# A change to a kernel

A Trainium2 kernel in raw Bass for eight cores. Each change is traced through the code before it is run; then its result is given, and at the end why.

## The reference

~~~python
import math
import jax, jax.numpy as jnp
from jax import lax
import numpy as np
D_MODEL = 1024
BATCH = 16
SEQ = 2048
DEPTH = 1
MIX_WIDTH = D_MODEL
ATTN_WIDTH = D_MODEL // 2
SGU_WIDTH = MIX_WIDTH - ATTN_WIDTH
HEAD_DIM = 64
N_HEADS = ATTN_WIDTH // HEAD_DIM
N_KV = 2
GQ = N_HEADS // N_KV
KV_WIDTH = N_KV * HEAD_DIM
WINDOW = 128
BLK = 128
SGU_GROUPS = 8
SGU_GROUP_DIM = SGU_WIDTH // SGU_GROUPS
CHUNK = 128
D_FF = ((8 * D_MODEL // 3) + 127) // 128 * 128
CONV_WIDTH = 3
PLE_DIM = 256
IN_WIDTH = ATTN_WIDTH + 2 * KV_WIDTH + 2 * SGU_WIDTH
RMS_EPS = 1e-6
LN_EPS = 1e-5
NEG_INF = -1e30
kernel_name = "hymba_style_swa_sgu_convffn_ple_encoder"
def rmsnorm(x, g):
    xf = x.astype(jnp.float32)
    y = xf * lax.rsqrt(jnp.mean(xf * xf, axis=-1, keepdims=True) + RMS_EPS)
    return (y * g.astype(jnp.float32)).astype(x.dtype)
def layernorm(x, g, b):
    xf = x.astype(jnp.float32)
    mu = jnp.mean(xf, axis=-1, keepdims=True)
    var = jnp.mean(jnp.square(xf - mu), axis=-1, keepdims=True)
    y = (xf - mu) * lax.rsqrt(var + LN_EPS)
    return (y * g.astype(jnp.float32) + b.astype(jnp.float32)).astype(x.dtype)
def alibi_slopes(n_heads):
    return jnp.exp2(-8.0 * jnp.arange(1, n_heads + 1, dtype=jnp.float32) / n_heads)
def band_blocks(t, nb):
    b = t.shape[0]
    tp = jnp.pad(t, ((0, 0), (BLK, BLK), (0, 0), (0, 0)))
    tp = tp.reshape(b, nb + 2, BLK, t.shape[2], t.shape[3])
    return jnp.concatenate([tp[:, :-2], tp[:, 1:-1], tp[:, 2:]], axis=2)
def windowed_gqa(q, k, v, sink):
    b, s = q.shape[0], q.shape[1]
    nb = s // BLK
    qb = q.reshape(b, nb, BLK, N_KV, GQ, HEAD_DIM)
    kb = band_blocks(k, nb)
    vb = band_blocks(v, nb)
    scores = jnp.einsum('bnqkgd,bnskd->bnkgqs', qb, kb).astype(jnp.float32)
    scores = scores * (HEAD_DIM ** -0.5)
    qi = jnp.arange(BLK)[:, None]
    kj = jnp.arange(3 * BLK)[None, :]
    dist = jnp.abs(qi + BLK - kj)
    key_pos = jnp.arange(nb)[:, None] * BLK - BLK + jnp.arange(3 * BLK)[None, :]
    valid = (dist <= WINDOW)[None] & ((key_pos >= 0) & (key_pos < s))[:, None, :]
    slopes = alibi_slopes(N_HEADS).reshape(N_KV, GQ)
    bias = -slopes[:, :, None, None] * dist.astype(jnp.float32)
    scores = jnp.where(valid[None, :, None, None], scores + bias[None, None], NEG_INF)
    sink_l = sink.astype(jnp.float32).reshape(N_KV, GQ)[None, None, :, :, None, None]
    m = jnp.maximum(jnp.max(scores, axis=-1, keepdims=True), sink_l)
    e = jnp.exp(scores - m)
    denom = jnp.sum(e, axis=-1, keepdims=True) + jnp.exp(sink_l - m)
    probs = (e / denom).astype(v.dtype)
    o = jnp.einsum('bnkgqs,bnskd->bnqkgd', probs, vb)
    return o.reshape(b, s, N_HEADS * HEAD_DIM)
def chunked_sgu(zu, zv, ln_g, ln_b, w_s, b_s):
    b, s = zu.shape[0], zu.shape[1]
    nc = s // CHUNK
    u = jax.nn.gelu(zu, approximate=True)
    vv = layernorm(jax.nn.gelu(zv, approximate=True), ln_g, ln_b)
    vv = vv.reshape(b, nc, CHUNK, SGU_GROUPS, SGU_GROUP_DIM)
    mixed = jnp.einsum('hts,bnshc->bnthc', w_s, vv) + b_s.T[None, None, :, :, None]
    return u * mixed.reshape(b, s, SGU_WIDTH)
def dwconv3_centred(h, w, bias):
    hp = jnp.pad(h, ((0, 0), (1, 1), (0, 0)))
    return hp[:, :-2] * w[0] + hp[:, 1:-1] * w[1] + hp[:, 2:] * w[2] + bias
def setup_inputs(seed: int = 0) -> dict:
    key = jax.random.key(seed)
    ks = jax.random.split(key, 24)
    f32 = jnp.float32
    nrm = lambda k, shape, scale: jax.random.normal(k, shape, f32) * scale
    gain = lambda k, shape: 1.0 + 0.02 * jax.random.normal(k, shape, f32)
    return {
        "x": jax.random.normal(ks[0], (BATCH, SEQ, D_MODEL), f32),
        "p": jax.random.normal(ks[1], (DEPTH, BATCH, SEQ, PLE_DIM), f32),
        "g_mix": gain(ks[2], (DEPTH, D_MODEL)),
        "w_in": nrm(ks[3], (DEPTH, D_MODEL, IN_WIDTH), D_MODEL ** -0.5),
        "attn_sink": nrm(ks[4], (DEPTH, N_HEADS), 0.5),
        "sgu_ln_g": gain(ks[5], (DEPTH, SGU_WIDTH)),
        "sgu_ln_b": nrm(ks[6], (DEPTH, SGU_WIDTH), 0.02),
        "sgu_w": nrm(ks[7], (DEPTH, SGU_GROUPS, CHUNK, CHUNK), CHUNK ** -0.5),
        "sgu_b": 1.0 + nrm(ks[8], (DEPTH, SGU_GROUPS, CHUNK), 0.02),
        "g_attn_out": gain(ks[9], (DEPTH, ATTN_WIDTH)),
        "g_sgu_out": gain(ks[10], (DEPTH, SGU_WIDTH)),
        "w_out": nrm(ks[11], (DEPTH, MIX_WIDTH, D_MODEL), MIX_WIDTH ** -0.5),
        "g_ffn": gain(ks[12], (DEPTH, D_MODEL)),
        "w_up": nrm(ks[13], (DEPTH, D_MODEL, 2 * D_FF), D_MODEL ** -0.5),
        "conv_w": nrm(ks[14], (DEPTH, CONV_WIDTH, D_FF), CONV_WIDTH ** -0.5),
        "conv_b": nrm(ks[15], (DEPTH, D_FF), 0.02),
        "w_down": nrm(ks[16], (DEPTH, D_FF, D_MODEL), D_FF ** -0.5),
        "g_ple": gain(ks[17], (DEPTH, D_MODEL)),
        "w_ple_gate": nrm(ks[18], (DEPTH, D_MODEL, D_MODEL), D_MODEL ** -0.5),
        "w_ple_proj": nrm(ks[19], (DEPTH, PLE_DIM, D_MODEL), PLE_DIM ** -0.5),
        "g_final": gain(ks[20], (D_MODEL,)),
    }
def reference(x, p, g_mix, w_in, attn_sink, sgu_ln_g, sgu_ln_b, sgu_w, sgu_b,
              g_attn_out, g_sgu_out, w_out, g_ffn, w_up, conv_w, conv_b, w_down,
              g_ple, w_ple_gate, w_ple_proj, g_final):
    b, s, _ = x.shape
    h = x
    splits = [ATTN_WIDTH, ATTN_WIDTH + KV_WIDTH, ATTN_WIDTH + 2 * KV_WIDTH,
              ATTN_WIDTH + 2 * KV_WIDTH + SGU_WIDTH]
    for i in range(DEPTH):
        a = rmsnorm(h, g_mix[i])
        z = a @ w_in[i]
        q, k, v, zu, zv = jnp.split(z, splits, axis=-1)
        q = q.reshape(b, s, N_HEADS, HEAD_DIM)
        k = k.reshape(b, s, N_KV, HEAD_DIM)
        v = v.reshape(b, s, N_KV, HEAD_DIM)
        attn_o = windowed_gqa(q, k, v, attn_sink[i])
        sgu_o = chunked_sgu(zu, zv, sgu_ln_g[i], sgu_ln_b[i], sgu_w[i], sgu_b[i])
        merged = jnp.concatenate([rmsnorm(attn_o, g_attn_out[i]),
                                  rmsnorm(sgu_o, g_sgu_out[i])], axis=-1)
        h = h + merged @ w_out[i]
        c = rmsnorm(h, g_ffn[i])
        gate, val = jnp.split(c @ w_up[i], 2, axis=-1)
        gate = dwconv3_centred(gate, conv_w[i], conv_b[i])
        h = h + (jax.nn.gelu(gate, approximate=True) * val) @ w_down[i]
        pg = jax.nn.sigmoid(rmsnorm(h, g_ple[i]) @ w_ple_gate[i])
        h = h + (p[i] @ w_ple_proj[i]) * pg
    return rmsnorm(h, g_final)
~~~

## The kernel

This version passes the check below. Parts that the changes do not touch are left out, as marked.

~~~python
import numpy as np
import concourse.bass as bass
import concourse.mybir as mybir
from concourse.bass_utils import run_bass_kernel_spmd
dt = mybir.dt
AF = mybir.ActivationFunctionType
ALU = mybir.AluOpType
F32, BF16 = dt.float32, dt.bfloat16
ESZ = {dt.float32: 4, dt.bfloat16: 2, dt.uint8: 1, dt.int32: 4, dt.uint32: 4,
       dt.float16: 2, dt.uint16: 2, dt.int16: 2}
GRAN = 64
SCRATCH = 4096
SB_BYTES = 219 * 1024
NLANE = 8
class Op:
    __slots__ = ("src", "idx", "issuer", "emit", "waits", "signals", "clock", "inc", "what")
class Sched:
# ... lines 18 to 38 left out
        self.psum = nc.alloc_psum_tensor("ps", [128, 8, 512], dt.float32)
        self.ps_rr = 0
        self.n_waits = 0
    def sb_view(self, off, shape, dtype):
        n = int(np.prod(shape))
        nb = n * ESZ[dtype]
        assert off % ESZ[dtype] == 0 and off + nb <= SB_BYTES, (off, nb)
        v = self.big[:, off:off + nb].bitcast(dtype)
        if len(shape) == 2:
            v = v.rearrange("p (a b) -> p a b", a=shape[0])
        elif len(shape) == 3:
            v = v.rearrange("p (a b c) -> p a b c", a=shape[0], b=shape[1])
        return v
    def ps_pair(self):
        b = 2 * (self.ps_rr % 4)
        self.ps_rr += 1
        return b
    def ps_bank(self, b, dtype=dt.float32):
# ... lines 57 to 76 left out
    def _record(self, src, issuer, emit, reads, writes, inc, deps=(), what=None):
        op = Op()
        op.src, op.issuer, op.emit, op.inc = src, issuer, emit, inc
# ... lines 80 to 84 left out
        wg = [self._granules(ap) for ap in writes]
        wg = wg + [g for g in rg if g[0]]
        rg = [g for g in rg if not g[0]]
        for (ps, a, b) in rg:
            np.maximum(need, self.sbW[a:b].max(axis=0), out=need)
        for (ps, a, b) in wg:
# ... lines 91 to 103 left out
        for s in np.nonzero(need > know)[0]:
# ... lines 105 to 107 left out
            waits.append((sname, int(need[s])))
# ... lines 109 to 114 left out
        for (ps, a, b) in rg:
            self.sbR[a:b, si] = op.idx
        for (ps, a, b) in wg:
# ... lines 118 to 126 left out
    def dma(self, q, out, in_, after=(), deps=(), **kw):
        lane = self.lanes[q][self.lane_rr[q] % NLANE]
        self.lane_rr[q] += 1
        reads = ([in_] if "DRam" not in type(in_.tensor).__name__ else []) + list(after)
        writes = [out] if "DRam" not in type(out.tensor).__name__ else []
        op = self._record(lane, q, lambda e: e.dma_start(out=out, in_=in_, **kw), reads, writes, 16, deps=deps, what=("dma", (out, in_), {}))
        op.signals = True
        return op
    def emit_all(self, final_wait_ops=()):
# ... lines 136 to 147 left out
        with ExitStack() as st:
            sems = {s: st.enter_context(nc.semaphore(f"s_{s}")) for s in used}
            block = st.enter_context(nc.Block())
            def run(ename):
                def body(e):
                    for o in self.stream[ename]:
# ... lines 154 to 156 left out
                        if o.signals:
                            ins.then_inc(sems[o.src], o.inc)
                    if ename == "sp":
                        for o in final_wait_ops:
                            e.wait_ge(sems[o.src], cnt[o.src][o.idx])
# ... lines 162 to 167 left out
class Ring:
    def __init__(self, views):
        self.v = views
        self.i = 0
    def next(self):
        r = self.v[self.i % len(self.v)]
        self.i += 1
        return r
D = 1024
SEQ = 2048
NSEQ = 2
NTOK = NSEQ * SEQ
NBLK = NTOK // 128
NPAIR = NBLK // 2
SB = SEQ // 128
DFF = 2816
NFC = 22
PW = 256
UPG = [(0, 4), (4, 4), (8, 4), (12, 4), (16, 3), (19, 3)]
RMS_EPS = 1e-6
LN_EPS = 1e-5
CK, CV, CZ = 512, 640, 768
WIN_COLS = 1792
def build_nc():
    nc = bass.Bass("TRN2", target_bir_lowering=False, dynamic_dma_scratch_size=SCRATCH)
# ... lines 193 to 206 stand in the diff
    ind_d = din("ind16", [16, 512])
    wsT_d = din("wsT", [128, 8 * 128])
    dtab_d = din("dtab", [128, 3 * 128])
    ident_d = din("ident", [128, 128])
    sink_d = din("sink", [8])
    lng_d = din("lng", [512])
    lnb_d = din("lnb", [512])
# ... lines 214 to 220 stand in the diff
        return S.op(eng, lambda e: getattr(e, fname)(*args, **kw), reads=r, writes=w, what=(fname, args, kw))
    def alloc(shape, dtype, align=64):
        n = int(np.prod(shape)) * ESZ[dtype]
        off = (top[0] + align - 1) // align * align
        top[0] = off + n
        assert top[0] <= SB_BYTES, f"SBUF overflow {top[0]}"
        return S.sb_view(off, shape, dtype)
    W_OFF = 0
    U_OFF = 45056
    Y_OFF = U_OFF + 19 * 4096
    G_OFF = U_OFF + 22 * 4096
    C_OFF = G_OFF + 20480
    wina = S.sb_view(W_OFF, [8, CZ], BF16)
    winb = S.sb_view(W_OFF + 8 * CZ * 2, [8, 1024], BF16)
    wout = S.sb_view(W_OFF + 8 * WIN_COLS * 2, [8, D], BF16)
    dn = S.sb_view(W_OFF, [NFC, D], BF16)
    upgs, upvs = [], []
    for (c0, G) in UPG:
        o = U_OFF + c0 * 4096
        upgs.append(S.sb_view(o, [8, G * 128], BF16))
        upvs.append(S.sb_view(o + 8 * G * 128 * 2, [8, G * 128], BF16))
    wg = S.sb_view(G_OFF, [8, D], BF16)
    wp = S.sb_view(G_OFF + 16384, [2, D], BF16)
    top[0] = C_OFF
    ident = alloc([128], BF16)
    gvec = alloc([32], F32)
    convp = alloc([NFC, 4], F32)
    nhalf = alloc([16], F32)
# ... lines 249 to 289 stand in the diff
        I("pool", "tensor_tensor", dst, t, nhalf[:, 0:k], ALU.pow, r=[t, nhalf], w=[dst])
    def ps(b, k=1):
        return S.psum[:, b:b + k, :].rearrange("p a b -> p (a b)")
    def scale_rows(wv, gcol):
# ... lines 294 to 335 stand in the diff
        pend.append((count[0] + k, fn))
    def flush(limit):
        while True:
            due = [p for p in pend if p[0] <= limit]
            if not due:
                return
            for p in due:
                pend.remove(p)
                p[1]()
    def job(fn, *a):
        flush(count[0])
# ... lines 347 to 369 stand in the diff
    for va in va_r:
        I("dve", "memset", va[:, :, :, 64:65], 1.0, w=[va])
    I("act", "activation", expsink[:, :], sinkb[:, :], AF.Exp, r=[sinkb], w=[expsink])
    for j in range(3):
# ... lines 374 to 400 stand in the diff
        b = S.ps_pair()
        pk, pv = ps(b), ps(b + 1)
        xT = xT_r[i % 2]
# ... lines 404 to 410 stand in the diff
            ts = slice(bb * 128, (bb + 1) * 128)
# ... lines 412 to 418 stand in the diff
              rs[:, bb:bb + 1], None, ALU.mult, r=[pv, rs], w=[va[:, bb, :, :]])
    qslot = {}
    def Q(i, half):
        if half == 0:
            qslot[i] = S.ps_pair()
        b = qslot[i]
        pq = ps(b + half)
        xT = xT_r[i % 2]
        for cc in range(2):
            c = 2 * half + cc
            for k in range(8):
                I("pe", "matmul", pq[:, cc * PW:(cc + 1) * PW], wina[:, k, c * 128:(c + 1) * 128], xT[:, k, :], start=(k == 0), stop=(k == 7),
                  r=[wina[:, k, c * 128:(c + 1) * 128], xT[:, k, :]], w=[pq])
# ... lines 432 to 465 stand in the diff
            g, c = h // 4, h % 4
# ... lines 467 to 474 stand in the diff
        den, rden = st[:, 0:8], st[:, 8:16]
        den4 = den.rearrange("p (g h) -> p g h", g=2)
# ... lines 477 to 487 stand in the diff
        st = stat_ring.next()
        def sq():
            I("act", "activation", dst[:, :], src[:, :], AF.Square, accum_out=st[:, 0:1], r=[src], w=[st[:, 0:1], dst])
            pool_rstd(st[:, 1:2], st[:, 0:1], 512, RMS_EPS)
            I("pool", "tensor_scalar", dst[:, :], src[:, :], st[:, 1:2], 1.0, ALU.mult, ALU.mult, r=[src, st[:, 1:2]], w=[dst])
        later(2, sq)
    gv_of, nn_of = {}, {}
    def UVZ(n):
        i, bb = n // 2, n % 2
        b = S.ps_pair()
        xT, ts = xblk(i, bb)
        for half in range(2):
            c0 = half * 512
            for k in range(8):
                I("pe", "matmul", ps(b + half), xT[:, k, ts], winb[:, k, c0:c0 + 512], start=(k == 0), stop=(k == 7),
                  r=[xT[:, k, ts], winb[:, k, c0:c0 + 512]], w=[ps(b + half)])
        gvu = gvu_r.next()
        gv_of[n] = gvu
        rs = rsx_r[i % 4][:, bb:bb + 1]
        I("act", "activation", gvu[:, :], ps(b, 2), AF.Gelu_apprx_tanh, scale=rs, r=[ps(b, 2), rs], w=[gvu])
        st = stat_ring.next()
# ... lines 509 to 515 stand in the diff
            I("dve", "bn_stats", bst, gv, r=[gv], w=[bst])
            I("dve", "bn_aggr", mv, bst, r=[bst], w=[mv])
            pool_rstd(rln, mv[:, 1:2], 1, LN_EPS)
            I("dve", "scalar_tensor_tensor", t2[:, :], gv, mv[:, 0:1], lng_bc[:, :], ALU.subtract, ALU.mult,
              r=[gv, mv, lng_bc], w=[t2])
        def bfn():
            I("dve", "scalar_tensor_tensor", nn[:, :], t2[:, :], rln, lnb_bc[:, :], ALU.mult, ALU.add,
              r=[t2, rln, lnb_bc], w=[nn])
        later(1, a)
        later(2 if bb == 0 else 4, bfn)
    def MIX(n):
        i, bb = n // 2, n % 2
        psb = ps(S.ps_pair())
        nn = nn_of.pop(n)
        for hh in range(8):
            cs = slice(hh * 64, (hh + 1) * 64)
            I("pe", "matmul", psb[:, cs], wsT[:, hh, :], nn[:, cs], start=(hh == 0), stop=False, skip_group_check=True,
              r=[wsT[:, hh, :], nn[:, cs]], w=[psb])
# ... lines 534 to 540 stand in the diff
    def transp(src, dst, b, c0):
        pb = ps(b).bitcast(BF16)
        for c in range(len(src)):
            s = src[c]
            I("pe", "transpose", pb[:, (c0 + c) * 128:(c0 + c + 1) * 128], s, ident[:, :], r=[s, ident], w=[ps(b)])
        return pb
    def T(n):
        b = S.ps_pair()
        aos, sgs = aos_of.pop(n), sgs_r[n % 2]
        src = [aos[:, c * 128:(c + 1) * 128] for c in range(4)] + [sgs[:, c * 128:(c + 1) * 128] for c in range(4)]
        pb = transp(src, None, b, 0)
        mT = mT_r.next()
        mT_of[n] = mT
        I("dve", "tensor_copy", mT[:, :, :], pb.rearrange("p (c t) -> p c t", c=8), r=[ps(b)], w=[mT])
    st_of = {}
    def OUT(n):
        b = S.ps_pair()
        mT = mT_of.pop(n)
        for half in range(2):
            hs = slice(half * 512, (half + 1) * 512)
# ... lines 561 to 582 stand in the diff
    def norm_to(src, dst, dstw):
        st = stat_ring.next()
        I("act", "activation", dst[:, :], src[:, :], AF.Square, accum_out=st[:, 0:1], r=[src], w=[st[:, 0:1], dst])
        pool_rstd(st[:, 1:2], st[:, 0:1], D, RMS_EPS)
        I("pool", "tensor_scalar", dst[:, :], src[:, :], st[:, 1:2], 1.0, ALU.mult, ALU.mult, r=[src, st[:, 1:2]], w=[dst])
    def prepA(b):
        hA = hA_r.next()
        S.dma("sp", hA[:, :], h_d[b * 128:(b + 1) * 128, :], deps=[st_of[b]])
        cb = cb_r.next()
        cb_of[b] = cb
        later(2, lambda: norm_to(hA, cb, None))
    def prepT(b):
        w, bb = b // 2, b % 2
        cb = cb_of.pop(b)
        p = S.ps_pair()
        pb = transp([cb[:, c * 128:(c + 1) * 128] for c in range(8)], None, p, 0)
        cT = cT_r[w % 2]
        o = 1 + bb * 128
        I("act", "activation", cT[:, :, o:o + 128], pb.rearrange("p (c t) -> p c t", c=8), AF.Copy, r=[ps(p)], w=[cT[:, :, o:o + 128]])
        oth = cT_r[(w + 1) % 2]
        if bb == 0:
            if w % WPS == 0:
                I("dve", "memset", cT[:, :, 0:1], 0.0, w=[cT[:, :, 0:1]])
            else:
                I("dve", "tensor_copy", cT[:, :, 0:1], oth[:, :, PW:PW + 1], r=[oth[:, :, PW:PW + 1]], w=[cT[:, :, 0:1]])
                I("dve", "tensor_copy", oth[:, :, PW + 1:PW + 2], cT[:, :, 1:2], r=[cT[:, :, 1:2]], w=[oth[:, :, PW + 1:PW + 2]])
        elif w % WPS == WPS - 1:
            I("dve", "memset", cT[:, :, PW + 1:PW + 2], 0.0, w=[cT[:, :, PW + 1:PW + 2]])
    tail_u = [None]
    def U(w, ci):
        gi = max(g for g in range(6) if UPG[g][0] <= ci)
# ... lines 614 to 643 left out
    def load_hR(b):
        assert len(live) < 4
        live.append(b)
        hR = hR_r.next()
        hR_of[b] = hR
        S.dma("sp", hR[:, :], h_d[b * 128:(b + 1) * 128, :], deps=[st_of[b]])
    def DN(b, half):
        bb = b % 2
        if half == 0:
            dslot[b] = S.ps_pair()
        p = dslot[b]
        hs = slice(half * 512, (half + 1) * 512)
        for ci in range(NFC):
            u = uT[:, ci, bb * 128:(bb + 1) * 128]
            I("pe", "matmul", ps(p + half), u, dn[:, ci, hs], start=(ci == 0), stop=(ci == NFC - 1),
              r=[u, dn[:, ci, hs]], w=[ps(p + half)])
        if half == 1:
            hR = hR_of[b]
# ... lines 662 to 669 stand in the diff
        norm_to(hR_of[b], db, None)
    def TD(b):
        db = db_of.pop(b)
        p = S.ps_pair()
        pb = transp([db[:, c * 128:(c + 1) * 128] for c in range(8)], None, p, 0)
        dT = dT_r.next()
        dT_of[b] = dT
        I("dve", "tensor_copy", dT[:, :, :], pb.rearrange("p (c t) -> p c t", c=8), r=[ps(p)], w=[dT])
    out_stores = []
    def P3(b):
        w, bb = b // 2, b % 2
        dT = dT_of.pop(b)
        pT = pT_r[w % 2]
# ... lines 683 to 696 left out
        I("act", "activation", sg[:, :], ps(p, 2), AF.Tanh, scale=0.5, r=[ps(p, 2)], w=[sg])
        I("dve", "scalar_tensor_tensor", sg[:, :], sg[:, :], 1.0, ps(q, 2), ALU.add, ALU.mult, r=[sg, ps(q, 2)], w=[sg])
        I("dve", "scalar_tensor_tensor", hR[:, :], sg[:, :], 0.5, hR[:, :], ALU.mult, ALU.add, r=[sg, hR], w=[hR])
        st = stat_ring.next()
        def sq():
            jk = sg[:, 0:D // 2].bitcast(BF16)
            I("act", "activation", jk, hR[:, :], AF.Square, accum_out=st[:, 0:1], r=[hR], w=[st[:, 0:1], jk])
            pool_rstd(st[:, 1:2], st[:, 0:1], D, RMS_EPS)
        def fin():
            I("dve", "scalar_tensor_tensor", hR[:, :], hR[:, :], st[:, 1:2], gfin_bc[:, :], ALU.mult, ALU.mult,
              r=[hR, st[:, 1:2], gfin_bc], w=[hR])
            out_stores.append(S.dma("sp", out_d[b * 128:(b + 1) * 128, :], hR[:, :]))
# ... lines 709 to 826 stand in the diff
_NC_CACHE = {}
def _host_layout(inp):
    f = np.float32
    w_in = np.asarray(inp["w_in"][0], f)
# ... lines 831 to 837 stand in the diff
    gvec = np.ascontiguousarray(np.concatenate([pk(inp["g_mix"][0]), pk(inp["g_ffn"][0]), pk(inp["g_ple"][0]), pk(g_mrg)], axis=1))
    cw = np.concatenate([np.asarray(inp["conv_w"][0], f), np.asarray(inp["conv_b"][0], f)[None]], axis=0)
    convp = np.ascontiguousarray(cw.reshape(4, NFC, 128).transpose(2, 1, 0).reshape(128, NFC * 4))
    bs8 = np.ascontiguousarray(np.asarray(inp["sgu_b"][0], f))
    ind16 = np.ascontiguousarray(np.tile(np.kron(np.eye(8, dtype=f), np.ones((1, 64), f)), (2, 1)))
    wsT = np.ascontiguousarray(np.asarray(inp["sgu_w"][0], f).transpose(2, 0, 1).reshape(128, 8 * 128))
    s_ = np.arange(128)[:, None, None]
    j_ = np.arange(3)[None, :, None]
    q_ = np.arange(128)[None, None, :]
# ... lines 847 to 858 stand in the diff
        "lng": np.ascontiguousarray(inp["sgu_ln_g"][0], dtype=f),
        "lnb": np.ascontiguousarray(inp["sgu_ln_b"][0], dtype=f),
        "gfin": np.ascontiguousarray(inp["g_final"], dtype=f),
    }
def kernel(**inputs):
    x = np.asarray(inputs["x"], np.float32)
    p = np.asarray(inputs["p"], np.float32)[0]
    common = _host_layout(inputs)
    if "nc" not in _NC_CACHE:
        _NC_CACHE["nc"] = build_nc()
    nc = _NC_CACHE["nc"]
    in_maps = []
    for c in range(8):
# ... lines 872 to 879 stand in the diff
~~~

## The check

Each version is built for the chip and then run in the instruction-level simulator with its race detector on. The run must end, and the outputs must be finite and agree with the reference within bounds. A version can fail by a data race, a semaphore race, a deadlock, NaN or inf, wrong values, a read of memory that it has not written, or a refusal by the build. The simulator fills memory that was never written with NaN and refuses most reads of bytes that still belong to an earlier tile.

## Change 1, to the kernel above

~~~diff
--- before.py
+++ after.py
@@ -193,14 +193,15 @@
     def din(name, shape):
         return nc.dram_tensor(name, list(shape), F32, kind="ExternalInput").ap()
     x_d = din("x", [NTOK, D])
-    xT_d = din("xT", [NSEQ, D, SEQ])
-    pT_d = din("pT", [NSEQ, 256, SEQ])
-    win_d = din("w_in_r", [D, WIN_COLS])
-    wout_d = din("w_out", [D, D])
-    wup_d = din("w_up", [D, 2 * DFF])
-    wdn_d = din("w_down", [DFF, D])
-    wpg_d = din("w_pg", [D, D])
-    wpp_d = din("w_pp", [256, D])
+    xT_d = din("xT", [NPAIR, 128, 8 * PW])
+    pT_d = din("pT", [NPAIR, 128, 2 * PW])
+    wina_d = din("w_in_a", [128, 8 * CZ])
+    winb_d = din("w_in_b", [128, 8 * 1024])
+    wout_d = din("w_out", [128, 8 * D])
+    wup_d = din("w_up", [128, 16 * DFF])
+    wdn_d = din("w_down", [128, NFC * D])
+    wpg_d = din("w_pg", [128, 8 * D])
+    wpp_d = din("w_pp", [128, 2 * D])
     gvec_d = din("gvec", [128, 32])
     convp_d = din("convp", [128, NFC * 4])
     bs8_d = din("bs8", [8, 128])
@@ -214,7 +215,6 @@
     gfin_d = din("gfin", [D])
     out_d = nc.dram_tensor("out", [NTOK, D], F32, kind="ExternalOutput").ap()
     h_d = nc.dram_tensor("hmid", [NTOK, D], F32, kind="Internal").ap()
-    rs_d = nc.dram_tensor("rsx", [NTOK, 1], F32, kind="Internal").ap()
     S = Sched(nc)
     top = [0]
     def I(eng, fname, *args, r=(), w=(), **kw):
@@ -249,41 +249,44 @@
     stat_ring = Ring([alloc([16], F32) for _ in range(24)])
     X_OFF = top[0]
     g_mix, g_ffn, g_ple, g_mrg = gvec[:, 0:8], gvec[:, 8:16], gvec[:, 16:24], gvec[:, 24:32]
-    xs_r = Ring([alloc([D], F32) for _ in range(2)])
+    x_r = [alloc([D], F32) for _ in range(8)]
     xT_r = [alloc([8, PW], BF16) for _ in range(2)]
-    rsb_r = [alloc([PW], F32) for _ in range(3)]
+    top[0] += 128
+    qT_r = [alloc([4, PW], BF16)]
+    junk = alloc([D], BF16)
+    R_OFF = top[0]
+    rsb_r = [alloc([PW], F32) for _ in range(2)]
+    expb = alloc([3, D], BF16)
+    qT_r.append(alloc([4, PW], BF16))
+    kz_r = [alloc([2, PW], BF16) for _ in range(2)]
+    va_r = [alloc([2, 2, 65], BF16) for _ in range(2)]
+    aos_r = [alloc([512], BF16) for _ in range(2)]
+    sgs_r = [alloc([512], BF16)]
+    mT_r = Ring([alloc([8, 128], BF16) for _ in range(2)])
     rsx_r = [alloc([4], F32) for _ in range(4)]
-    junk = alloc([D], BF16)
-    expb = alloc([3, D], BF16)
-    expsink = alloc([8], F32)
-    sinkb = alloc([8], F32)
-    qT_r = [alloc([4, PW], BF16) for _ in range(2)]
-    kz_r = [alloc([2, PW], BF16) for _ in range(3)]
-    va_r = [alloc([2, 2, 65], BF16) for _ in range(3)]
-    ao_r = Ring([alloc([512], F32) for _ in range(2)])
-    aos_r = Ring([alloc([512], BF16) for _ in range(2)])
-    sgs_r = [alloc([512], BF16) for _ in range(2)]
-    mT_r = Ring([alloc([8, 128], BF16) for _ in range(2)])
-    xr_r = Ring([alloc([D], F32) for _ in range(2)])
-    E_OFF = top[0]
-    E_r = Ring([alloc([3, D], BF16) for _ in range(1)])
     X_END = top[0]
     top[0] = Y_OFF
     gvu_r = Ring([alloc([D], F32) for _ in range(2)])
-    t2_r = Ring([alloc([512], F32) for _ in range(1)])
+    t2 = alloc([512], F32)
     nn_r = Ring([alloc([512], BF16) for _ in range(2)])
-    sgo_r = Ring([alloc([512], F32) for _ in range(2)])
+    sgo = alloc([512], F32)
+    ao = sgo
     wsT = alloc([8, 128], BF16)
     lng_bc = alloc([512], F32)
     lnb_bc = alloc([512], F32)
     bs2x = alloc([128], BF16)
     ind16 = alloc([512], BF16)
-    E_r.v.append(alloc([3, D], BF16))
-    assert top[0] <= C_OFF, top[0]
-    dtab = S.sb_view(E_OFF, [3, 128], F32)
-    bsf = S.sb_view(E_OFF + 1536, [128], F32)
-    bsd = S.sb_view(E_OFF + 2048, [128], F32)
-    bslo = S.sb_view(E_OFF + 2560, [128], BF16)
+    ones = alloc([128], BF16)
+    E_r = Ring([alloc([D], BF16) for _ in range(4)])
+    dg = alloc([4, 128], BF16)
+    rsh_r = [alloc([2], BF16) for _ in range(2)]
+    rsl_r = [alloc([2], F32) for _ in range(2)]
+    expsink = alloc([8], F32)
+    sinkb = alloc([8], F32)
+    sgs_r.append(alloc([512], BF16))
+    assert top[0] <= C_OFF, top[0] - C_OFF
+    dtab = E_r.v[0].bitcast(F32)[:, 0:384].rearrange("p (j q) -> p j q", j=3)
+    bsf, bsd, bslo = E_r.v[1].bitcast(F32)[:, 0:128], E_r.v[1].bitcast(F32)[:, 128:256], E_r.v[2][:, 0:128]
     def pool_rstd(dst, ss, n, eps, k=1):
         t = stat_ring.next()[:, 0:k]
         I("pool", "tensor_scalar", t, ss, 1.0 / n, eps, ALU.mult, ALU.add, r=[ss], w=[t])
@@ -294,42 +297,33 @@
         I("dve", "tensor_scalar", wv, wv, gcol, None, ALU.mult, r=[wv, gcol], w=[wv])
     def wdma(dst, src):
         S.dma("pool", dst, src)
-    def kp(src):
-        return src.rearrange("(k p) n -> p k n", p=128)
-    def load_xs(b):
-        xs = xs_r.next()
-        S.dma("sp", xs[:, :], x_d[b * 128:(b + 1) * 128, :])
-        return xs
+    def wk(dst, src, k0, k1, n):
+        wdma(dst[:, k0:k1, :], src[:, k0 * n:k1 * n].rearrange("p (k n) -> p k n", n=n))
+    def load_x(n):
+        S.dma("sp", x_r[n % 8][:, :], x_d[n * 128:(n + 1) * 128, :])
     def load_xT(i):
-        s, t0 = (2 * i) // SB, ((2 * i) % SB) * 128
-        wdma(xT_r[i % 2][:, :, :], kp(xT_d[s, :, t0:t0 + PW]))
-    xss_of = {}
+        wdma(xT_r[i % 2][:, :, :], xT_d[i].rearrange("p (k t) -> p k t", k=8))
     def stats_x(i):
-        xss_of[i] = [load_xs(2 * i + bb) for bb in range(2)]
-    def stats_y(i):
-        xss = xss_of.pop(i)
-        rsx = rsx_r[i % 4]
+        rsx, rsh, rsl = rsx_r[i % 4], rsh_r[i % 2], rsl_r[i % 2]
         st = stat_ring.next()
         for bb in range(2):
-            xs = xss[bb]
+            xs = x_r[(2 * i + bb) % 8]
             ss = st[:, bb:bb + 1]
             I("act", "activation", junk[:, :], xs[:, :], AF.Square, accum_out=ss, r=[xs], w=[ss, junk])
         pool_rstd(rsx[:, 0:2], st[:, 0:2], D, RMS_EPS, 2)
+        I("pool", "tensor_copy", rsh[:, :], rsx[:, 0:2], r=[rsx], w=[rsh])
+        I("pool", "tensor_tensor", rsl[:, :], rsx[:, 0:2], rsh[:, :], ALU.subtract, r=[rsx, rsh], w=[rsl])
         I("pool", "tensor_scalar", rsx[:, 2:4], rsx[:, 0:2], 0.125, 1.0, ALU.mult, ALU.mult, r=[rsx[:, 0:2]], w=[rsx[:, 2:4]])
-        later(3, lambda: stats_z(i))
-    def stats_z(i):
-        rsx = rsx_r[i % 4]
-        ops = []
         for bb in range(2):
-            b = 2 * i + bb
-            ops.append(S.dma("sp", rs_d[b * 128:(b + 1) * 128, :], rsx[:, bb:bb + 1]))
-        src = rs_d[2 * i * 128:2 * i * 128 + PW, :].rearrange("t o -> (t o)").partition_broadcast(128)
-        S.dma("sp", rsb_r[i % 3][:, :], src, deps=ops)
-    xr_of = {}
-    def load_xr(n):
-        xr = xr_r.next()
-        xr_of[n] = xr
-        S.dma("sp", xr[:, :], x_d[n * 128:(n + 1) * 128, :])
+            I("pool", "tensor_scalar", dg[:, bb, :], ident[:, :], rsx[:, bb:bb + 1], 1.0, ALU.mult, ALU.mult, r=[ident, rsx], w=[dg[:, bb, :]])
+            I("pool", "tensor_scalar", dg[:, 2 + bb, :], ident[:, :], rsl[:, bb:bb + 1], 1.0, ALU.mult, ALU.mult, r=[ident, rsl], w=[dg[:, 2 + bb, :]])
+    def RB(i):
+        b = S.ps_pair()
+        for hl in range(2):
+            I("pe", "matmul", ps(b)[:, 0:PW], ones[:, :], dg[:, 2 * hl:2 * hl + 2, :].rearrange("p a b -> p (a b)"),
+              start=(hl == 0), stop=(hl == 1), r=[ones, dg[:, 2 * hl:2 * hl + 2, :]], w=[ps(b)])
+        rsb = rsb_r[i % 2]
+        I("dve", "tensor_copy", rsb[:, :], ps(b)[:, 0:PW], r=[ps(b)], w=[rsb])
     pend = []
     count = [0]
     def later(k, fn):
@@ -347,23 +341,23 @@
         fn(*a)
         count[0] += 1
     I("pool", "memset", nhalf[:, :], -0.5, w=[nhalf])
+    I("pool", "memset", ones[:, :], 1.0, w=[ones])
+    for n in range(2):
+        load_x(n)
+    S.dma("sp", gvec[:, :], gvec_d)
+    wdma(ident[:, :], ident_d)
     load_xT(0)
-    for kk in range(0, 8, 4):
-        wdma(wina[:, kk:kk + 4, :], kp(win_d[kk * 128:(kk + 4) * 128, 0:CZ]))
-    for kk in range(0, 8, 4):
-        wdma(winb[:, kk:kk + 4, :], kp(win_d[kk * 128:(kk + 4) * 128, CZ:WIN_COLS]))
-    S.dma("sp", gvec[:, :], gvec_d)
-    stats_x(0)
+    for k in range(0, 8, 4):
+        wk(wina, wina_d, k, k + 4, CZ)
     S.dma("sp", sinkb[:, :], sink_d.partition_broadcast(128))
-    S.dma("sp", dtab[:, :, :], dtab_d.rearrange("p (j q) -> p j q", j=3))
+    S.dma("sp", dtab, dtab_d.rearrange("p (j q) -> p j q", j=3))
     S.dma("sp", bsf[0:8, :], bs8_d)
     S.dma("sp", bsf[8:16, :], bs8_d)
+    for n in range(2, 4):
+        load_x(n)
     S.dma("sp", lng_bc[:, :], lng_d.partition_broadcast(128))
     S.dma("sp", lnb_bc[:, :], lnb_d.partition_broadcast(128))
-    stats_y(0)
-    pend.pop()
-    stats_z(0)
-    stats_x(1)
+    S.dma("sp", convp[:, :, :], convp_d.rearrange("p (c f) -> p c f", f=4))
     for kz in kz_r:
         I("dve", "memset", kz[64:128, 0, :], 0.0, w=[kz[:, 0, :]])
         I("dve", "memset", kz[0:64, 1, :], 0.0, w=[kz[:, 1, :]])
@@ -374,27 +368,28 @@
         for h in range(8):
             dst = expb[:, j, h * 128:(h + 1) * 128]
             I("act", "activation", dst, dtab[:, j, :], AF.Exp, scale=-(2.0 ** (-(h + 1))), r=[dtab[:, j, :]], w=[dst])
+    stats_x(0)
+    for k in range(0, 8, 4):
+        wk(winb, winb_d, k, k + 4, 1024)
+    load_xT(1)
+    wdma(wsT[:, :, :], wsT_d.rearrange("p (h t) -> p h t", h=8))
+    wdma(ind16[0:16, :], ind_d)
+    wk(wout, wout_d, 0, 4, D)
+    wk(wout, wout_d, 4, 8, D)
+    for k in range(8):
+        scale_rows(wina[:, k, :], g_mix[:, k:k + 1])
     I("dve", "tensor_copy", bs2x[0:16, :], bsf[0:16, :], r=[bsf], w=[bs2x])
     I("dve", "tensor_tensor", bsd[0:16, :], bsf[0:16, :], bs2x[0:16, :], ALU.subtract, r=[bsf, bs2x], w=[bsd])
     I("dve", "tensor_copy", bslo[0:16, :], bsd[0:16, :], r=[bsd], w=[bslo])
     S.dma("sp", bs2x[8:16, :], bslo[8:16, :])
-    for k in range(8):
-        scale_rows(wina[:, k, :], g_mix[:, k:k + 1])
-    load_xT(1)
-    wdma(wsT[:, :, :], wsT_d.rearrange("p (h t) -> p h t", h=8))
-    wdma(ind16[0:16, :], ind_d)
-    wdma(ident[:, :], ident_d)
-    for kk in range(0, 8, 4):
-        wdma(wout[:, kk:kk + 4, :], kp(wout_d[kk * 128:(kk + 4) * 128, :]))
-    S.dma("sp", convp[:, :, :], convp_d.rearrange("p (c f) -> p c f", f=4))
     def up_load(gi, part):
         c0, G = UPG[gi]
         dst = (upgs, upvs)[part][gi]
-        o = part * DFF + c0 * 128
-        wdma(dst[:, :, :], kp(wup_d[:, o:o + G * 128]))
+        o = c0 * 2048 + part * G * 1024
+        wdma(dst[:, :, :], wup_d[:, o:o + G * 1024].rearrange("p (k n) -> p k n", k=8))
     def up_scale(gi, part, k):
         dst = (upgs, upvs)[part][gi]
-        scale_rows(dst[:, k, :], g_ffn[:, k:k + 1])
+        I("pool", "tensor_scalar", dst[:, k, :], dst[:, k, :], g_ffn[:, k:k + 1], 1.0, ALU.mult, ALU.mult, r=[dst[:, k, :], g_ffn], w=[dst[:, k, :]])
     def xblk(i, bb):
         return xT_r[i % 2], slice(bb * 128, (bb + 1) * 128)
     def KV(i):
@@ -404,7 +399,7 @@
         for k in range(8):
             I("pe", "matmul", pk[:, 0:PW], wina[:, k, CK:CK + 128], xT[:, k, :], start=(k == 0), stop=(k == 7),
               r=[wina[:, k, CK:CK + 128], xT[:, k, :]], w=[pk])
-        kz = kz_r[i % 3]
+        kz = kz_r[i % 2]
         I("act", "activation", kz[0:64, 0, :], pk[0:64, 0:PW], AF.Copy, r=[pk], w=[kz[:, 0, :]])
         I("act", "activation", kz[64:128, 1, :], pk[64:128, 0:PW], AF.Copy, r=[pk], w=[kz[:, 1, :]])
         for bb in range(2):
@@ -412,7 +407,7 @@
             for k in range(8):
                 I("pe", "matmul", pv[:, ts], xT[:, k, ts], wina[:, k, CV:CV + 128], start=(k == 0), stop=(k == 7),
                   r=[wina[:, k, CV:CV + 128], xT[:, k, ts]], w=[pv])
-        va = va_r[i % 3]
+        va = va_r[i % 2]
         rs = rsx_r[i % 4]
         for bb in range(2):
             I("dve", "tensor_scalar", va[:, bb, :, 0:64], pv[:, bb * 128:(bb + 1) * 128].rearrange("p (g d) -> p g d", g=2),
@@ -432,34 +427,32 @@
         if half == 1:
             pqq = ps(b, 2).rearrange("p (c t) -> p c t", c=4)
             qT = qT_r[i % 2]
-            rsb = rsb_r[i % 3]
+            rsb = rsb_r[i % 2]
             I("dve", "tensor_tensor", qT[:, :, :], pqq, rsb[:, :].unsqueeze(1).to_broadcast([128, 4, PW]), ALU.mult,
               r=[ps(b, 2), rsb], w=[qT])
     Ebuf = {}
     def js_of(n):
         return [j for j in range(3) if n // SB == (n - 1 + j) // SB]
     def SC(n, j):
-        if n not in Ebuf:
-            Ebuf[n] = E_r.next()
         if j not in js_of(n):
             return
-        E = Ebuf[n]
+        E = E_r.next()
+        Ebuf[n, j] = E
         kb = n - 1 + j
         b = S.ps_pair()
         qT = qT_r[(n // 2) % 2]
-        kz = kz_r[(kb // 2) % 3]
+        kz = kz_r[(kb // 2) % 2]
         qs = slice((n % 2) * 128, (n % 2) * 128 + 128)
         ks = slice((kb % 2) * 128, (kb % 2) * 128 + 128)
         for g in range(2):
             I("pe", "matmul", ps(b + g), kz[:, g, ks], qT[:, :, qs], start=True, stop=True,
               r=[kz[:, g, ks], qT[:, :, qs]], w=[ps(b + g)])
         rs8 = rsx_r[(kb // 2) % 4][:, 2 + kb % 2:3 + kb % 2]
-        I("act", "activation", E[:, j, :], ps(b, 2), AF.Exp, scale=rs8, r=[ps(b, 2), rs8], w=[E[:, j, :]])
-        later(1, lambda: I("dve", "tensor_tensor", E[:, j, :], E[:, j, :], expb[:, j, :], ALU.mult,
-                           r=[E[:, j, :], expb[:, j, :]], w=[E[:, j, :]]))
+        I("act", "activation", E[:, :], ps(b, 2), AF.Exp, scale=rs8, r=[ps(b, 2), rs8], w=[E])
+        later(1, lambda: I("dve", "tensor_tensor", E[:, :], E[:, :], expb[:, j, :], ALU.mult,
+                           r=[E, expb[:, j, :]], w=[E]))
     aos_of = {}
     def PV(n):
-        E = Ebuf.pop(n)
         b = S.ps_pair()
         js = js_of(n)
         for h in range(8):
@@ -467,8 +460,8 @@
             o = ps(b + g)[:, c * 65:(c + 1) * 65]
             for j in js:
                 kb = n - 1 + j
-                va = va_r[(kb // 2) % 3][:, kb % 2, g, :]
-                e = E[:, j, h * 128:(h + 1) * 128]
+                va = va_r[(kb // 2) % 2][:, kb % 2, g, :]
+                e = Ebuf[n, j][:, h * 128:(h + 1) * 128]
                 I("pe", "matmul", o, e, va, start=(j == js[0]), stop=(j == js[-1]), r=[e, va], w=[o])
         pd = S.psum[:, b:b + 2, 0:260].rearrange("p g (h d) -> p g h d", d=65)
         st = stat_ring.next()
@@ -477,11 +470,10 @@
         I("dve", "tensor_tensor", den4, pd[:, :, :, 64], expsink[:, :].rearrange("p (g h) -> p g h", g=2), ALU.add,
           r=[ps(b, 2), expsink], w=[den])
         I("dve", "reciprocal", rden, den, r=[den], w=[rden])
-        ao = ao_r.next()
         I("dve", "tensor_tensor", ao[:, :].rearrange("p (g h d) -> p g h d", g=2, h=4), pd[:, :, :, 0:64],
           rden.rearrange("p (g h) -> p g h", g=2).unsqueeze(3).to_broadcast([128, 2, 4, 64]), ALU.mult,
           r=[ps(b, 2), rden], w=[ao])
-        aos = aos_r.next()
+        aos = aos_r[n % 2]
         aos_of[n] = aos
         rms_scale(ao, aos)
     def rms_scale(src, dst):
@@ -509,7 +501,6 @@
         st2 = stat_ring.next()
         bst, mv, rln = st[:, 0:6], st[:, 8:10], st2[:, 0:1]
         gv = gvu[:, 0:512]
-        t2 = t2_r.next()
         nn = nn_r.next()
         nn_of[n] = nn
         def a():
@@ -534,7 +525,6 @@
         I("pe", "matmul", psb[:, :], bs2x[0:16, :], ind16[0:16, :], start=False, stop=True, skip_group_check=True,
           r=[bs2x, ind16], w=[psb])
         gvu = gv_of.pop(n)
-        sgo = sgo_r.next()
         I("dve", "tensor_tensor", sgo[:, :], psb, gvu[:, 512:1024], ALU.mult, r=[psb, gvu], w=[sgo])
         rms_scale(sgo, sgs_r[n % 2])
     mT_of = {}
@@ -561,22 +551,30 @@
             for k in range(8):
                 I("pe", "matmul", ps(b + half), mT[:, k, :], wout[:, k, hs], start=(k == 0), stop=(k == 7),
                   r=[mT[:, k, :], wout[:, k, hs]], w=[ps(b + half)])
-        xr = xr_of.pop(n)
+        xr = x_r[n % 8]
         I("dve", "tensor_tensor", xr[:, :], ps(b, 2), xr[:, :], ALU.add, r=[ps(b, 2), xr], w=[xr])
-        st_of[n] = S.dma("sp", h_d[n * 128:(n + 1) * 128, :], xr[:, :])
+        def store():
+            st_of[n] = S.dma("sp", h_d[n * 128:(n + 1) * 128, :], xr[:, :])
+        later(2, store)
+        if n + 8 < NBLK:
+            later(6, lambda: load_x(n + 8))
     top[0] = X_OFF
     hA_r = Ring([alloc([D], F32) for _ in range(2)])
+    cb_r = Ring([alloc([D], BF16) for _ in range(2)])
+    uT = alloc([NFC, PW], BF16)
+    pT_r = [alloc([2, PW], BF16)]
+    top[0] = X_OFF + 6 * 4096
+    gfin_bc = alloc([D], F32)
+    sg = alloc([D], F32)
     cT_r = [alloc([8, PW + 2], BF16) for _ in range(2)]
-    cb_r = Ring([alloc([D], BF16) for _ in range(2)])
-    gfin_bc = alloc([D], F32)
+    top[0] = X_OFF + 8 * 4096 + 2 * 4096 + 128
     t1_r = Ring([alloc([PW], F32) for _ in range(2)])
     ge_r = Ring([alloc([PW], BF16) for _ in range(2)])
-    uT = alloc([NFC, PW], BF16)
+    pT_r.append(alloc([2, PW], BF16))
+    top[0] = R_OFF
+    hR_r = Ring([alloc([D], F32) for _ in range(4)])
     db_r = Ring([alloc([D], BF16) for _ in range(1)])
     dT_r = Ring([alloc([8, 128], BF16) for _ in range(1)])
-    pT_r = [alloc([2, PW], BF16) for _ in range(2)]
-    sg = alloc([D], F32)
-    hR_r = Ring([alloc([D], F32) for _ in range(4)])
     NW = NTOK // PW
     WPS = SEQ // PW
     cb_of = {}
@@ -662,8 +660,7 @@
             I("dve", "tensor_tensor", hR[:, :], ps(p, 2), hR[:, :], ALU.add, r=[ps(p, 2), hR], w=[hR])
     db_of, dT_of = {}, {}
     def load_pT(w):
-        s, t0 = w // WPS, (w % WPS) * PW
-        wdma(pT_r[w % 2][:, :, :], kp(pT_d[s, :, t0:t0 + PW]))
+        wdma(pT_r[w % 2][:, :, :], pT_d[w].rearrange("p (k t) -> p k t", k=2))
     def p3A(b):
         db = db_r.next()
         db_of[b] = db
@@ -709,118 +706,106 @@
             live.remove(b)
         later(1, sq)
         later(3, fin)
-    fill = []
-    for gi in range(5):
-        for part in range(2):
-            fill.append(lambda gi=gi, part=part: up_load(gi, part))
+    fill = [lambda gi=gi, part=part: up_load(gi, part) for gi in range(5) for part in range(2)]
     sc_fill = [lambda gi=gi, part=part, k=k: up_scale(gi, part, k) for gi in range(5) for part in range(2) for k in range(8)]
-    load_xr(0)
-    load_xr(1)
-    ready = [0]
+    loaded = [0]
     def ok(n):
         return 0 <= n < NBLK
+    def dn_load(c0, c1):
+        wk(dn, wdn_d, c0, c1, D)
     for i in range(NPAIR + 2):
         new = i < NPAIR
         a, b = 2 * i - 1, 2 * i
-        order = [(SC, a, 0), (KV, i), (MIX, b - 2), (T, a - 2), (SC, a, 1), (Q, i, 0), (Q, i, 1), (SC, a, 2), (OUT, a - 2),
-                 (MIX, b - 1), (SC, b, 0), (PV, a), (T, b - 2), (UVZ, b), (SC, b, 1), (OUT, b - 2), (SC, b, 2),
-                 (UVZ, b + 1), (PV, b)]
+        order = [(SC, a, 0), (RB, i), (KV, i), (MIX, b - 2), (SC, a, 1), (T, a - 2), (Q, i, 0), (Q, i, 1), (SC, a, 2),
+                 (MIX, b - 1), (T, b - 2), (OUT, a - 2), (SC, b, 0), (PV, a), (SC, b, 1), (OUT, b - 2), (SC, b, 2),
+                 (UVZ, b), (PV, b), (UVZ, b + 1)]
+        if i == NPAIR:
+            order = [(SC, a, 0), (prepT, 0), (MIX, b - 2), (SC, a, 1), (T, a - 2), (prepT, 1), (MIX, b - 1), (PV, a), (OUT, a - 2),
+                     (T, b - 2), (prepT, 2), (prepT, 3), (OUT, b - 2)]
+        if i == NPAIR + 1:
+            order = [(U, 0, 0), (T, a - 2), (U, 0, 1), (OUT, a - 2)]
         m = 0
         for jb in order:
-            if not (new if jb[0] in (KV, Q) else ok(jb[1])):
+            if not (new if jb[0] in (KV, Q, RB) else jb[0] in (U, prepT) or ok(jb[1])):
                 continue
             job(*jb)
             m += 1
-            if jb[0] is KV and i == 0:
+            if i == 0 and jb[0] is Q and jb[2] == 1:
                 for k in range(8):
                     scale_rows(winb[:, k, :], g_mix[:, k:k + 1])
-            if jb[0] is OUT and ok(jb[1] + 2):
-                later(2, lambda n=jb[1] + 2: load_xr(n))
-            if m % 3 == 1 and len(sc_fill) > 8 * (10 - ready[0]):
+            if i == 1 and jb == (SC, b, 0):
+                for k in range(8):
+                    scale_rows(wout[:, k, :], g_mrg[:, k:k + 1])
+            if m == 9 and i + 1 < NPAIR:
+                stats_x(i + 1)
+            if m % 3 == 1 and 8 * loaded[0] + len(sc_fill) > 80:
                 sc_fill.pop(0)()
         if i == 0:
-            stats_y(1)
-            stats_x(2)
-            for k in range(8):
-                scale_rows(wout[:, k, :], g_mrg[:, k:k + 1])
+            for n in range(4, 8):
+                load_x(n)
         if i + 2 < NPAIR:
             load_xT(i + 2)
-            later(4, lambda i=i: stats_y(i + 2))
-        if i + 3 < NPAIR:
-            later(5, lambda i=i: stats_x(i + 3))
-        ready[0] = 10 - len(fill)
-        if fill:
+        loaded[0] = 10 - len(fill)
+        if fill and i > 0:
             fill.pop(0)()
+        if i == NPAIR - 3:
+            later(8, lambda: prepA(0))
+        if i == NPAIR - 2:
+            later(10, lambda: prepA(1))
         if i == NPAIR - 1:
-            for c in ((0, 7), (7, 14)):
-                wdma(dn[:, c[0]:c[1], :], wdn_d[c[0] * 128:c[1] * 128, :].rearrange("(c p) n -> p c n", p=128))
+            dn_load(0, 7)
+            dn_load(7, 14)
+            later(4, lambda: prepA(2))
+            later(8, lambda: prepA(3))
         if i == NPAIR:
-            for b in range(2):
-                prepA(b)
+            for part in range(2):
+                up_load(5, part)
+            S.dma("sp", gfin_bc[:, :], gfin_d.partition_broadcast(128))
     while sc_fill:
         sc_fill.pop(0)()
-    flush(1 << 30)
-    for part in range(2):
-        up_load(5, part)
-    wdma(dn[:, 14:22, :], wdn_d[14 * 128:22 * 128, :].rearrange("(c p) n -> p c n", p=128))
-    for kk in range(0, 8, 4):
-        wdma(wg[:, kk:kk + 4, :], kp(wpg_d[kk * 128:(kk + 4) * 128, :]))
-    wdma(wp[:, :, :], kp(wpp_d))
-    S.dma("sp", gfin_bc[:, :], gfin_d.partition_broadcast(128))
-    for b in range(2):
-        prepT(b)
-    for b in range(2, 4):
-        prepA(b)
-    flush(1 << 30)
-    for b in range(2, 4):
-        prepT(b)
+    later(3, lambda: dn_load(14, 22))
+    later(4, lambda: wk(wg, wpg_d, 0, 8, D))
+    later(4, lambda: wk(wp, wpp_d, 0, 2, D))
     late = [lambda part=part, k=k: up_scale(5, part, k) for part in range(2) for k in range(8)]
     late2 = [lambda k=k: scale_rows(wg[:, k, :], g_ple[:, k:k + 1]) for k in range(8)]
-    for w in range(NW + 1):
-        up = w < NW
-        if up:
-            for ci in range(NFC):
-                if ci == 4:
-                    for b in (2 * w, 2 * w + 1):
-                        load_hR(b)
-                    load_pT(w)
-                if ci == 3 and w >= 1:
-                    p3A(2 * w - 2)
-                if ci in (6, 12) and 2 * (w + 2) < NBLK:
-                    prepA(2 * (w + 2) + (ci == 12))
-                job(U, w, ci)
-                if w == 0 and 10 <= ci < 18:
-                    late.pop(0)()
-                    late.pop(0)()
-                if w == 1 and 6 <= ci < 14:
-                    late2.pop(0)()
+    for w in range(NW):
+        for ci in range(2 if w == 0 else 0, NFC):
+            if ci == 4:
+                for b in (2 * w, 2 * w + 1):
+                    load_hR(b)
+                load_pT(w)
+            if ci == 3 and w >= 1:
+                p3A(2 * w - 2)
+            if ci in (6, 12) and 2 * (w + 2) < NBLK:
+                prepA(2 * (w + 2) + (ci == 12))
+            job(U, w, ci)
+            if w == 0 and 8 <= ci < 16:
+                late.pop(0)()
+                late.pop(0)()
+            if w == 1 and 6 <= ci < 14:
+                late2.pop(0)()
+        last = w == NW - 1
         seqs = []
         if w >= 1:
             seqs.append((TD, 2 * w - 2))
-        if up:
-            seqs.append((DN, 2 * w, 0))
-        if w + 2 < NW:
+        seqs.append((DN, 2 * w, 0))
+        if not last and w + 2 < NW:
             seqs.append((prepT, 2 * (w + 2)))
-        if up:
-            seqs.append((DN, 2 * w, 1))
-        if w >= 1:
-            seqs.append((P3, 2 * w - 2))
-            seqs.append((TD, 2 * w - 1))
-        if up:
-            seqs.append((DN, 2 * w + 1, 0))
+        seqs.append((DN, 2 * w, 1))
+        if w >= 1 and not last:
+            seqs += [(P3, 2 * w - 2), (TD, 2 * w - 1)]
+        seqs.append((DN, 2 * w + 1, 0))
         if w + 2 < NW:
             seqs.append((prepT, 2 * (w + 2) + 1))
-        if up:
-            seqs.append((DN, 2 * w + 1, 1))
-        if w >= 1:
+        seqs.append((DN, 2 * w + 1, 1))
+        if last:
+            seqs += [(P3, 2 * w - 2), (TD, 2 * w - 1), (P3, 2 * w - 1), (TD, 2 * w), (P3, 2 * w), (TD, 2 * w + 1), (P3, 2 * w + 1)]
+        elif w >= 1:
             seqs.append((P3, 2 * w - 1))
         for jb in seqs:
             job(*jb)
-            if jb[0] is TD and jb[1] % 2 == 0:
+            if jb[0] is TD and jb[1] + 1 < NBLK and (jb[1] % 2 == 0 or last):
                 p3A(jb[1] + 1)
-        if w == NW - 1:
-            p3A(2 * w)
-            flush(1 << 30)
     flush(1 << 30)
     S.emit_all(out_stores)
     return nc
@@ -831,7 +816,17 @@
     q, k, v = w_in[:, 0:512], w_in[:, 512:640], w_in[:, 640:768]
     zu, zv = w_in[:, 768:1280], w_in[:, 1280:1792]
     q4 = q.reshape(D, 2, 4, 64).transpose(0, 2, 1, 3).reshape(D, 512)
-    w_in_r = np.ascontiguousarray(np.concatenate([q4, k, v, zv, zu], axis=1))
+    w_in_a = np.concatenate([q4, k, v], axis=1)
+    w_in_b = np.concatenate([zv, zu], axis=1)
+    def kp(w):
+        w = np.asarray(w, f)
+        return np.ascontiguousarray(w.reshape(-1, 128, w.shape[1]).transpose(1, 0, 2).reshape(128, -1))
+    w_up = np.asarray(inp["w_up"][0], f)
+    ups = []
+    for (c0, G) in UPG:
+        for part in range(2):
+            o = part * DFF + c0 * 128
+            ups.append(kp(w_up[:, o:o + G * 128]))
     def pk(vec):
         return np.asarray(vec, f).reshape(8, 128).T
     g_mrg = np.concatenate([np.asarray(inp["g_attn_out"][0], f), np.asarray(inp["g_sgu_out"][0], f)])
@@ -847,12 +842,9 @@
     dist = np.abs(q_ + 128 - (j_ * 128 + s_)).astype(f)
     dtab = np.ascontiguousarray(np.where(dist <= 128, dist, f(1e6)).astype(f).reshape(128, 384))
     return {
-        "w_in_r": w_in_r,
-        "w_out": np.ascontiguousarray(inp["w_out"][0], dtype=f),
-        "w_up": np.ascontiguousarray(inp["w_up"][0], dtype=f),
-        "w_down": np.ascontiguousarray(inp["w_down"][0], dtype=f),
-        "w_pg": np.ascontiguousarray(inp["w_ple_gate"][0], dtype=f),
-        "w_pp": np.ascontiguousarray(inp["w_ple_proj"][0], dtype=f),
+        "w_in_a": kp(w_in_a), "w_in_b": kp(w_in_b), "w_out": kp(inp["w_out"][0]),
+        "w_up": np.ascontiguousarray(np.concatenate(ups, axis=1)),
+        "w_down": kp(inp["w_down"][0]), "w_pg": kp(inp["w_ple_gate"][0]), "w_pp": kp(inp["w_ple_proj"][0]),
         "gvec": gvec, "convp": convp, "bs8": bs8, "ind16": ind16, "wsT": wsT, "dtab": dtab,
         "ident": np.eye(128, dtype=f),
         "sink": np.ascontiguousarray(inp["attn_sink"][0], dtype=f),
@@ -872,8 +864,8 @@
         m = dict(common)
         xc = x[2 * c:2 * c + 2]
         m["x"] = np.ascontiguousarray(xc.reshape(NTOK, D))
-        m["xT"] = np.ascontiguousarray(xc.transpose(0, 2, 1))
-        m["pT"] = np.ascontiguousarray(p[2 * c:2 * c + 2].transpose(0, 2, 1))
+        m["xT"] = np.ascontiguousarray(xc.reshape(NPAIR, PW, 8, 128).transpose(0, 3, 2, 1).reshape(NPAIR, 128, 8 * PW))
+        m["pT"] = np.ascontiguousarray(p[2 * c:2 * c + 2].reshape(NPAIR, PW, 2, 128).transpose(0, 3, 2, 1).reshape(NPAIR, 128, 2 * PW))
         in_maps.append(m)
     res = run_bass_kernel_spmd(nc, in_maps, core_ids=list(range(8)))
     return np.concatenate([r["out"].reshape(NSEQ, SEQ, D) for r in res.results], axis=0).astype(np.float32)
~~~

### Trace

**1. Hunks in order.**
- Inputs: pre-packed `[128, ...]` DRAM layouts; `rs_d` removed.
- Buffers: `x_r` of 8 slots holds x until OUT; `kz_r`, `va_r`, `rsb_r` shrink to 2; `ao = sgo`; single `t2`; `E_r` of 4 slots, one per j; new `ones`, `dg`, `rsh_r`, `rsl_r`.
- `stats_x` builds diagonals; `RB` broadcasts them through PE and a PSUM pair.
- Startup reordered; `up_scale` moves to pool.
- KV, Q, SC and PV use modulo 2 and E per (n, j).
- MIX writes the shared `sgo`; OUT defers its store by 2 jobs and the `load_x(n + 8)` by 6.
- Phase-2 views are placed over x_r, xT_r, qT_r[0], junk and the R region.
- Main loop: new orders, early `prepA`, U and prepT inside phase 1, and a new tail.
- Host: packing to match.

**2. Space.** C_OFF = 45056 + 90112 + 20480 = 155648. Constants end at 158016: ident 256, gvec 128, convp 352, nhalf aligned to 156416, 24 stat slots of 64. So X_OFF = 158016. Adding x_r 32768, xT_r 8192, a gap of 128, qT 2048 and junk 2048 gives R_OFF = 203200. Then rsb 2048, expb 6144, qT 2048 and kz 2048 reach 215488; va ends at 216584; aos runs 216640 to 218688, sgs to 219712, mT to 223808, rsx to 224016. The limit is 224256, so it fits by 240 bytes. The Y region starts at 122880 and ends 32640 bytes in, under 32768. Phase-2 hR, db and dT need 20480 from R_OFF, ending at 223680. No refusal here.

**3. RB.** Does anything read `dg` or `ones` unwritten? `ones` gets its memset at the top, `wdma(ident...)` precedes `stats_x(0)`, and RB(0) comes after it. For later pairs `stats_x(i + 1)` runs at m == 9, and RB is the second job of the next trip. At i = 0 the first nine jobs are RB, KV, Q, Q, SC, SC, SC, UVZ, PV, so m == 9 is reached at PV(0), with blocks 2 and 3 loaded. Pool reads only SBUF and the copy out of PSUM is on DVE, as the Trainium skill's PSUM page requires. The host split rsh/rsl is a plain high and low part: the low diagonal uses `rsl`, the high one uses `rsx` rounded to bf16. Closed.

**4. E ring and kz.** Trip i, with a = 2i-1: SC a0, a1, a2, b0 take four slots, then PV(a) frees three; b1 and b2 follow, then PV(b). Four slots suffice. kz and va of pairs i-1 and i are all that SC and PV of a and b use, with KV(i) overwriting pair i-2. SC(a, 0) reads block 2i-2, in pair i-1. Modulo 2 holds.

**5. The shared sgo in a middle trip.** `job` flushes `count[0]`, calls fn, then increments, so `later(2, sq)` from job position p is issued before position p+2. Positions: MIX(b-2) 3, MIX(b-1) 9, PV(a) 13, PV(b) 18. The sq calls fall at 5, 11, 15 and next-trip 0. No overwrite in a middle trip.

**6. The same alias at i = NPAIR = 16.** The order has `(MIX, b - 1), (PV, a)` adjacent: MIX(31) at position 6, PV(31) at 7. MIX(31) writes `sgo` at once and queues its sq for position 8. At position 7 flush does not reach it, and PV(31) writes `ao`, the same bytes. The sq at 8 then normalises attention output into `sgs_r[1]`. Dependency tracking follows recording order, so it keeps this order faithfully. T(31) later merges attention in place of the SGU half: finite wrong values in block 31. A fault is found.

**7. prepA against the x slots.** Offsets from X_OFF: hA at 0 and 4096 (x_r[0], x_r[1]); cb at 8192 and 10240 (both halves of x_r[2]); uT from 12288 to 23552 (x_r[3..5]); gfin x_r[6]; sg x_r[7].
At the end of i = 13, `later(8, lambda: prepA(0))` is queued at count C. OUT(24), the last user of x_r[0], ran in trip 13 with its store two jobs later, so hA[0] is free. But when is cb[0] written? prepA(0) runs before position 8 of trip 14 and queues `norm_to(hA, cb, None)` for C+10, before position 10. x_r[2] then holds block 26 (26 % 8 = 2), loaded after OUT(18). OUT(26) is `(OUT, b - 2)` with b = 28, which is trip 14 at position 15. All 20 jobs count in that trip, since every index is valid.
So norm_to writes bytes 0..2047 of x_r[2] before OUT(26) reads it as the residual: columns 0..511 of block 26 become pairs of bf16 read as fp32.

**8. What follows for cb[0].** OUT(26) then does `xr = ps + xr` over all 4096 bytes of x_r[2], after the pool write of cb (a tracked write after write). Nothing refills cb[0] until prepT(0), at position 1 of trip 16: prepA(1) uses cb[1], and prepA(2)'s norm_to comes at C+6 of trip 16, after it. prepT(0) therefore transposes the fp32 words of h block 26 viewed as bf16. Per row 512 of the 1024 elements are the low halves of fp32 sums; their exponent field is mantissa bits 14..7, in effect arbitrary. All ones occurs about once in 256, so 128 × 512 / 256 ≈ 256 elements are NaN or inf, and many others are enormous.

**9. Does it reach the output?** prepT(0) copies into cT[0] columns 1..128, which U(0, ·) contracts over all k. Any NaN in a token's column makes its gate and val values NaN, then DN, P3 and the out rows of block 0. A PE transpose against ident also does not clean such values. No memset or rescale lies between.

**10. Remaining places.** prepA(1): hA[1] is x_r[1], block 25, done in trip 14; cb[1] is written in trip 15 after OUT(26) and its store. prepT(2) and prepT(3) at positions 10 and 11 follow their norm_to calls at 6 and 10. uT starts at U(0, 0) in trip 17, when only x_r[7] is still awaited by OUT(31). up_load(5) over gvu, t2 and nn follows MIX(31). wg over sgo is loaded later still. These close. Lines 80 to 84 and 91 to 103 of `_record` are left out; the hazards above lie in issue order, so waits cannot mend them.

**11. Weighing.** Two faults are certain on every schedule. The cb[0]/x_r[2] overlap in trip 14 comes first in the program and gives non-finite bf16 values when block 0 is transposed. The sgo/ao overwrite in trip 16 gives only finite errors in block 31. Since accesses are ordered through recorded dependencies, no race is expected. The forecast is NaN or inf first, with wrong values as the alternative.

Verdict before the run: it produces NaN or inf (chance of passing: 3 in 100).

### Result

The version produced NaN or inf.

~~~text
NonfiniteError: ps has 219 nan elements, 0.167083740234375%
~~~

## Trying a fix

Steps 7 and 8 explain `ps has 219 nan elements`: 0.167083740234375% makes 131072 elements, the [128, 1024] bf16 view `prepT(0)` reads. Step 6 stands too. The same slip: `gfin_bc` overwrites `x_r[6]` before block 30's deferred store. Repairs must delay `prepA(0)`, `PV(31)` and that DMA.

~~~diff
--- before.py
+++ after.py
@@ -721,5 +721,5 @@
                  (UVZ, b), (PV, b), (UVZ, b + 1)]
         if i == NPAIR:
-            order = [(SC, a, 0), (prepT, 0), (MIX, b - 2), (SC, a, 1), (T, a - 2), (prepT, 1), (MIX, b - 1), (PV, a), (OUT, a - 2),
+            order = [(SC, a, 0), (prepT, 0), (MIX, b - 2), (SC, a, 1), (T, a - 2), (prepT, 1), (MIX, b - 1), (OUT, a - 2), (PV, a),
                      (T, b - 2), (prepT, 2), (prepT, 3), (OUT, b - 2)]
         if i == NPAIR + 1:
@@ -749,7 +749,6 @@
         if fill and i > 0:
             fill.pop(0)()
-        if i == NPAIR - 3:
-            later(8, lambda: prepA(0))
         if i == NPAIR - 2:
+            later(4, lambda: prepA(0))
             later(10, lambda: prepA(1))
         if i == NPAIR - 1:
@@ -761,5 +760,5 @@
             for part in range(2):
                 up_load(5, part)
-            S.dma("sp", gfin_bc[:, :], gfin_d.partition_broadcast(128))
+            later(3, lambda: S.dma("sp", gfin_bc[:, :], gfin_d.partition_broadcast(128)))
     while sc_fill:
         sc_fill.pop(0)()
~~~

`prepA(0)` now writes `cb` at position 6 of trip 15, after block 26's store and before `prepT(0)`. `PV(31)` at position 8 follows the flush of MIX's `sq`; its own `sq` precedes T(31). The `gfin_bc` load is recorded at position 3 of trip 17, after block 30's store at 1. No space total changes. The left-out U lines, moved partly into phase 1, carry the remaining risk. Chance of passing: 87 in 100.

The patched version passed the check.

The pass confirms the three moves together; no hunk ran alone, no chip ran the patched version. It cures the overlaps, giving up 16 jobs of `prepA(0)`'s lead and the earlier `gfin_bc` load. "`prepT(0)` reads" is only likely, since an fp32 `ps(b, 2)` also has 131072 elements. "Repairs must delay" is too strong: separate bytes for `cb`, `ao` and `gfin_bc` would also serve. The printed lines show no further place.

## Why change 1 failed

Dependencies follow recorded order, as the code of `_record` and `later` is used here, and cannot mend a wrong order: a write over shared bytes has to be recorded after their last read, deferred stores included. Before the change `cb` came after its bytes' last users, `sgo` and `ao` were separate, and `flush(1 << 30)` preceded `gfin_bc`. A chip (not run) would execute the same wrong order and be harmed.

The trace in hindsight. The forecast was right. Step 7 decided it by setting `norm_to` before `OUT(26)`, and step 8's estimate agrees with the count.

Step 3, "The host split rsh/rsl", is false: Pool instructions in `stats_x` compute both.

Step 11, "Two faults are certain", counts one too few: there are three. `OUT(30)`, job 12 of trip 16, defers its store by 2, to job 1 of trip 17, while the `gfin_bc` DMA is recorded at the end of trip 16. The store then sends gfin to `h_d` as block 30. Step 10's "when only x_r[7] is still awaited" is therefore false: at `U(0, 0)`, job 0 of trip 17, the store from `x_r[6]` is still pending.

Step 6's overwrite follows from the code but is not shown by the message.

To carry over. When later-phase buffers are laid over live ones and work is moved earlier with deferred calls, compute the job position of every deferred write and compare it with the last read and the deferred store of the bytes beneath. A tracker that follows recorded order will faithfully keep a wrong order.
